# A change to a kernel

A Trainium2 kernel in raw Bass. Each change is traced through the code before it is run; then its result is given, and at the end why.

## The inputs

From the reference program:

~~~python
D_MODEL = 1024
BATCH = 1
SEQ = 256
DEPTH = 1
MEM_LEN = 256
HEAD_DIM = 64
LRU_WIDTH = D_MODEL // 2
LRU_BLOCKS = 8
LRU_BLOCK_W = LRU_WIDTH // LRU_BLOCKS
CONV_W = 4
LRU_C = 8.0
MOBA_HEADS = 4
MOBA_WIDTH = MOBA_HEADS * HEAD_DIM
MOBA_BLOCK = 256
MOBA_TOPK = 3
Q_CHUNK = 128
MEM_HEADS = 4
MEM_WIDTH = MEM_HEADS * HEAD_DIM
MIX_WIDTH = LRU_WIDTH + MOBA_WIDTH + MEM_WIDTH
IN_WIDTH = 2 * LRU_WIDTH + 3 * MOBA_WIDTH + MEM_WIDTH
D_FF = ((8 * D_MODEL // 3 + 127) // 128) * 128
NORM_EPS = 1e-6
DEPTH_2 = 2
CHUNK = 64
Q_BLOCK = 128
EPS = 1e-6
MAX_OFFSET = 4096
HG_HEADS = 4
HG_DK = 128
HG_DV = 128
HG_WIDTH = HG_HEADS * HG_DV
MLA_HEADS = 8
MLA_NOPE = 64
MLA_ROPE = 32
MLA_V = 64
MLA_Q_LORA = 384
MLA_KV_LORA = 256
MLA_DQK = MLA_NOPE + MLA_ROPE
MLA_WIDTH = MLA_HEADS * MLA_V
ROPE_BASE = 10000.0
N_EXPERTS = 16
N_GROUPS = 4
EXPERTS_PER_GROUP = N_EXPERTS // N_GROUPS
TOPK_GROUPS = 1
TOP_K = 2
D_EXPERT = 512
IN_COLS = int(sum(IN_SIZES))
_drawn_inputs = setup_inputs
def setup_inputs(seed=0):
    out = dict(first_inputs(seed))
    for name, value in second_inputs(seed + 1).items():
        if name != "x":
            out[name + "_2"] = value
    return out
def setup_inputs(seed=0):
    import zlib
    import numpy as np
    out = dict(_drawn_inputs(seed))
    spreads = {}
    factors = {'ffn1_norm': 3.167,
     'mix_norm': 4.784,
     'mem_norm': 8.0,
     'lru_a_b': 27.211,
     'lru_x_b': 21.348,
     'moba_q_norm': 6.528,
     'moba_k_norm': 4.124,
     'mem_q_norm': 5.165,
     'mem_k_norm': 8.0,
     'ffn2_norm': 3.191,
     'norm1_g_2': 4.068,
     'hg_lb_logits_2': 4.631,
     'hg_norm_g_2': 29.069,
     'q_norm_g_2': 21.704,
     'kv_norm_g_2': 19.268,
     'final_g_2': 8.724,
     'lru_conv_b': 3.359,
     'norm2_g_2': 8.0,
     'router_bias_2': 8.0}
    for name, (base, spread) in spreads.items():
        noise = np.random.default_rng([zlib.crc32(name.encode()), seed]).standard_normal(out[name].shape)
        drawn = base * np.exp(spread * noise) if base else spread * noise
        out[name] = __import__('jax').numpy.asarray(drawn.astype(out[name].dtype))
    for name, factor in factors.items():
        out[name] = (out[name] * factor).astype(out[name].dtype)
    return out
~~~

## The kernel

This version passes the check below. Parts that the changes do not touch are left out, as marked.

~~~python
from contextlib import ExitStack
import numpy as np
import concourse.bass as bass
from concourse import mybir
F32 = mybir.dt.float32
F32R = mybir.dt.float32r
I32 = mybir.dt.int32
U8 = mybir.dt.uint8
ALU = mybir.AluOpType
ACT = mybir.ActivationFunctionType
AX = mybir.AxisListType
P = 128
SEQ = 256
T = SEQ // P
D = 1024
# ... lines 16 to 25 left out
MH = 8
DQK = NOPE + ROPE
NE, NG, EPG, DE = 16, 4, 4, 512
# ... lines 29 to 43 left out
HALF, QUART = P // 2, P // 4
WIDE = (3, 6, 9, 12)
NARROW = tuple(p for p in range(1, NE) if p not in WIDE)
# ... lines 47 to 56 left out
def build(nc, a):
    ctx = ExitStack()
    with ctx:
        def sb(name, shape, dt=F32):
            return ctx.enter_context(nc.sbuf_tensor("sb_" + name, shape, dt))
        def sem(name):
            return ctx.enter_context(nc.semaphore(name))
        bank = [ctx.enter_context(nc.psum_tensor(f"bank{i}", [P, 512], F32)) for i in range(8)]
# ... lines 65 to 67 left out
        xn = sb("xn", [P, T, D])
# ... lines 69 to 73 left out
        gbc = sb("gbc", [P, D])
        ident = sb("ident", [P, P])
        ones = sb("ones", [P, P])
# ... lines 77 to 91 left out
        rope_t = sb("rope_t", [P, 12, T, 16])
        pos_i = sb("pos_i", [P, T], I32)
        ranks = sb("ranks", [P, 3, NE])
        rank = ranks[:, 0, :]
        router = sb("router", [P, KC, 32])
        rbias = sb("rbias", [P, NE])
        fits = sb("fits", [P, 8], I32)
        by_slot = sb("by_slot", [P, 8])
        w_slot = by_slot[:, 0:1]
# ... lines 101 to 106 stand in the diff
            n = int(np.prod(shape))
            assert at + n <= ARENA, (at, shape)
            v = arena[:, at:at + n]
# ... lines 110 to 189 left out
        diag = view(19008, KC, P)
# ... lines 191 to 218 left out
        put = rounded("put", 18432, SEQ)
# ... lines 220 to 224 left out
        ye_quarter = view(16384, SEQ)
        ahead = (view(8192, TILE), view(18688, TILE), view(20736, TILE), xn[:, :, :].rearrange("p t d -> p (t d)"))
        pick = rounded("pick", 22784, T, PICKS)
        rt = dist[:, :, :].rearrange("p t (a b) -> p (t a) b", b=T * NE)
        before = view(24096, P)
# ... lines 230 to 237 left out
        def slots_of(e):
            return P if e in WIDE else QUART if e in QUARTER else HALF
        def input_of(e):
            if e == 0:
# ... lines 242 to 247 stand in the diff
        def param(tile, name, ap, n):
            at = sum(v[2] for v in rows.values() if v[0] == tile)
            rows[name] = (tile, at, n)
# ... lines 251 to 342 left out
        tiles_used = sem("tiles_used")
# ... lines 344 to 360 left out
            if kind in (512, 1024):
                return w.rearrange("p (k n) -> p k n", n=kind)
            return w[:, 0:KC * kind].rearrange("p (k n) -> p k n", k=KC)
# ... lines 364 to 373 stand in the diff
            if e == 1 and kind in FIRST[0:4]:
                return 6 + FIRST.index(kind)
            if kind in ("d0", "d1"):
                return 6 * NE - 2 + ("d0", "d1").index(kind) if e == NE - 1 else 10 + 6 * (e - 1) + ORDER.index(kind)
            return 10 + 6 * (e - 2) + ORDER.index(kind)
        def wide_tile(kind, e):
            return 6 * WIDE.index(e) + FIRST.index(kind)
# ... lines 381 to 400 left out
        def _(sp):
# ... lines 402 to 405 left out
            def load(pos, src, i=0, step=RING):
                if not (isinstance(i, int) and pos < RING):
                    sp.wait_ge(tiles_used, step * i + (before_in_slot(pos) + 1))
# ... lines 409 to 419 left out
            for entry in stream:
# ... lines 421 to 424 left out
                if len(entry) == 4:
                    _, gate, up, down = entry
# ... lines 427 to 438 left out
                    def gate_up(p, e, i=0):
                        load(pos + tile_of("g0", p), half(gate, e, 0), i, STEP)
                        load(pos + tile_of("g1", p), half(gate, e, 1), i, STEP)
                        load(pos + tile_of("u1", p), half(up, e, 1), i, STEP)
                    def down_up(p, e, e_before, i=0):
                        load(pos + tile_of("u0", p), half(up, e, 0), i, STEP)
                        load(pos + tile_of("d0", p - 1), down_half(e_before, 0), i, STEP)
                        load(pos + tile_of("d1", p - 1), down_half(e_before, 1), i, STEP)
# ... lines 447 to 470 left out
                _, n, gate, up, down = entry
# ... lines 472 to 508 left out
            sp.dma_start(a["out"][0].rearrange("(t p) d -> p t d", p=P), xn[:, :, :]).then_inc(s["out_stored"], 16)
# ... lines 510 to 513 left out
            def link(ins):
                done[0] += 1
                ins.then_inc(s["pool_chain"], 1)
                pool.wait_ge(s["pool_chain"], done[0])
# ... lines 518 to 599 left out
        def _(act):
            A = act.activation
            def used(name):
                pos = place[name[0]] + name[1] if isinstance(name, tuple) else place[name]
                act.wait_ge(tiles_used, pos + 1)
# ... lines 605 to 615 left out
            def rows(t):
                norms[0] += 1
                act.wait_ge(s["inv"], norms[0])
                c = slice(512, D)
                A(xn[:, t, c], x[:, t, c], ACT.Copy, scale=stat[:, 4, t:t + 1]).then_inc(s["xn_act"], 1)
# ... lines 621 to 644 left out
            def every_token(l):
                pos0 = place[f"moe.{l}"]
                def step(e, i=0):
                    act.wait_ge(tiles_used, RING * i + (pos0 + tile_of("g1", e) + 1))
# ... lines 649 to 675 left out
            def split(name, after=None, halves=(0, 1)):
# ... lines 677 to 679 left out
                for half in halves:
                    c = slice(half * TILE // 2, (half + 1) * TILE // 2)
                    A(mix_hi(name)[:, c], ring[:, at % RING, c], ACT.Copy).then_inc(s["mix_hi"], 1)
            def ffn_begin(name, halves=(0, 1)):
                pos = place[name]
                act.wait_ge(ring_full[pos % RING], 16 * (pos // RING + 1))
                for half in halves:
                    c = slice(half * TILE // 2, (half + 1) * TILE // 2)
                    A(w_hi[:, 0, c], ring[:, pos % RING, c], ACT.Copy).then_inc(s["w_hi"], 1)
            def ffn(name, n, base, between=None):
                pos0 = place[name]
                def split(i, q):
                    act.wait_ge(ring_full[(pos0 + q) % RING], 16 * i + 16 * ((pos0 + q) // RING + 1))
                    if q >= 2:
                        act.wait_ge(tiles_used, RING * i + (pos0 + q - 1))
                    for half in range(2):
                        c = slice(half * TILE // 2, (half + 1) * TILE // 2)
                        A(w_hi[:, q % 2, c], ring[:, (pos0 + q) % RING, c], ACT.Copy).then_inc(s["w_hi"], 1)
                def silu(i, c):
                    p = c % 2
                    act.wait_ge(tiles_used, RING * i + (pos0 + ffn_pos(n, "gate", c) + 1))
# ... lines 701 to 703 left out
                def hidden(i, c):
                    act.wait_ge(s["product"], 2 * i + (base + c + 1))
                    A(hid_hi[:, c % 2, :], small_a[:, c % 2, :], ACT.Copy).then_inc(s["hid_hi"], 1)
# ... lines 707 to 725 left out
            def sparse(l):
                pos0 = place[f"moe.{l}"]
                def consumed(kind, e, i=0):
                    act.wait_ge(tiles_used, STEP * i + (pos0 + tile_of(kind, e) + 1))
                def hi(kind, e, i=0):
# ... lines 731 to 734 left out
                    else:
                        act.wait_ge(tiles_used, STEP * i + (pos0 + tile_of(FIRST[j % 6 + 3], e) + 1 - STEP))
                    for half in range(2):
                        c = slice(half * TILE // 2, (half + 1) * TILE // 2)
                        A(moe_hi[:, j % 3, c], ring[:, at % RING, c], ACT.Copy).then_inc(s["moe_hi"], 1)
# ... lines 740 to 743 left out
                def first_window():
                    act.wait_ge(s["routed"], l + 1)
                    act.wait_ge(s["w_psum"], NE * l)
                    A(pick_own.rearrange("p t (a s) -> p t a s", s=HALF),
                      pick[:, :, 0:HALF].bitcast(F32).unsqueeze(2).broadcast_to([P, T, P // HALF, HALF]),
                      ACT.Copy).then_inc(s["pick_own"], 1)
                def window(e, i=0):
                    off = act.value_load(order_i[0:1, 1, bass.ds(TURN * i + e, 1)], min_val=0, max_val=T * SEQ)
                    act.wait_ge(s["w_psum"], TURN * i + (NE * l + e))
                    if e in WIDE:
                        A(pick_own, pick[:, :, bass.ds(off, P)].bitcast(F32), ACT.Copy).then_inc(s["pick_own"], 1)
                        A(xw_parts[0][:, :, :], xg[:, :, bass.ds(off, P)], ACT.Copy)
                        A(xw_wide, xg[:, :, bass.ds(off, P)], ACT.Copy).then_inc(s["wide_in"], 1)
                    else:
                        n = slots_of(e)
                        A(pick_own.rearrange("p t (a s) -> p t a s", s=n),
                          pick[:, :, bass.ds(off, n)].bitcast(F32).unsqueeze(2).broadcast_to([P, T, P // n, n]),
                          ACT.Copy).then_inc(s["pick_own"], 1)
                        A(input_of(e), xg[:, :, bass.ds(off, n)], ACT.Copy).then_inc(s["narrow_in"], 1)
                def silu(e, i=0):
                    n = 4 * slots_of(e)
                    consumed("g1", e, i)
                    if e:
                        act.wait_ge(s["m_prod"], TURN * i + (NE * l + e))
                    A(small_a[:, 0, 0:n], bank[4][:, 0:n], ACT.Silu).then_inc(s["m_silu"], 1)
                def hid_high(e, i=0):
                    act.wait_ge(s["m_hidT"], TURN * i + (NE * l + e + 1))
                    if e in WIDE:
                        A(hidT_hi, bank[4][:, :], ACT.Copy).then_inc(s["m_hid_hi"], 1)
                    else:
                        A(hidT_quarter if e in QUARTER else hidT_half, bank[4][:, 0:4 * slots_of(e)], ACT.Copy).then_inc(s["m_hid_hi"], 1)
                def ye_high(e, i=0):
                    consumed("d1", e, i)
                    if e:
                        act.wait_ge(s["scattered"], TURN * i + (NE * l + e))
                    if e in WIDE:
                        for half in range(2):
                            ins = A(ye_parts[:, 0, half * 512:(half + 1) * 512], bank[6 + half][:, :], ACT.Copy)
                    elif e in QUARTER:
                        ins = A(ye_quarter, bank[6][:, 0:SEQ], ACT.Copy)
                    else:
                        ins = A(ye_half, bank[6][:, :], ACT.Copy)
                    ins.then_inc(s["ye_hi"], 1)
# ... lines 787 to 795 left out
                def half_behind_wide(e, i=0):
                    hi("d1", e - 1, i)
                    ye_high(e - 1, i)
                    window(e + 1, i)
# ... lines 800 to 807 stand in the diff
                        hi("u0", e + 1, i)
                    hid_high(e, i)
                first_window()
# ... lines 811 to 818 left out
                ye_high(0)
# ... lines 820 to 822 left out
                with act.Fori(0, (NE - 4) // TURN) as i:
                    quarter(2, i)
                    wide(3, i)
# ... lines 826 to 832 stand in the diff
                    ins = A(dst[:, r, :], src(r), ACT.Exp, bias=stat[:, 4, r:r + 1], scale=scale,
                            accum_out=stat[:, 5, r:r + 1])
                return ins
# ... lines 836 to 840 left out
            for r, name in enumerate(HEAD_GAINS[0:2]):
# ... lines 842 to 847 left out
            A(xn[:, 0, :], x[:, 0, :], ACT.Square, scale=D ** -0.5, accum_out=stat[:, 0, 0:1]).then_inc(s["sq"], 4)
# ... lines 849 to 872 left out
            A(v2[:, 1], two[2], ACT.Copy).then_inc(s["v_out"], 1)
# ... lines 874 to 890 left out
            A(v2[:, 0], two[2], ACT.Copy).then_inc(s["v_out"], 1)
# ... lines 892 to 926 left out
            A(mixT[:, 6:8, :], PT_BANK[1][0][:, :].rearrange("p (a c) -> p a c", a=2), ACT.Copy).then_inc(s["mix_heads"], 1)
# ... lines 928 to 930 left out
            A(ada_rows, bank[0][:, :], ACT.Copy).then_inc(s["ada_rows"], 1)
# ... lines 932 to 935 left out
            for l in range(LAYERS):
# ... lines 937 to 951 left out
                if l == 0:
                    act.wait_ge(s["ada_turned"], 3)
                    A(ada_rows, bank[3][:, :], ACT.Copy).then_inc(s["ada_rows"], 1)
# ... lines 955 to 1051 left out
                A(oaT_parts[0][:, :, :], oaT[:, :, :], ACT.Copy).then_inc(s["oaT_hi"], 1)
                for name, after in (("br_a1", "br_b1"), ("w_out1", "br_b1"), ("w_out2", "br_a0")):
                    split(f"{name}.{l}", after=f"{after}.{l}")
                for k in range(KC):
                    if k % 2 == 0:
                        act.wait_ge(s["mergedT"], 4 * l + k // 2 + 1)
                    ins = A(mT_parts[0][:, k, :], bank[4 + k // 2][:, (k % 2) * SEQ:(k % 2 + 1) * SEQ], ACT.Copy)
                    if k % 2:
                        ins.then_inc(s["mT_act"], 1)
                split(f"w_out3.{l}", after=f"br_a1.{l}")
# ... lines 1062 to 1068 stand in the diff
                    sparse(l)
                with act.Else():
                    every_token(l)
                    if l < LAYERS - 1:
                        for name, n in SLOT_COUNTS["act"]:
                            act.sem_inc(s[name], n)
            norm()
        @block.tensor
        def _(pe):
            mm, tr = pe.matmul, pe.transpose
            def landed(pos, i=0, step=1):
                if is_ahead(pos):
                    pe.wait_ge(ahead_full, 16 * AHEAD * sum(pos >= place[f"moe.{l}"] for l in range(LAYERS)))
                    return
# ... lines 1083 to 1089 stand in the diff
                    turns[0] += 1
                order = [(t, k) for t in range(T) for k in ks]
                if turns[0] == 1:
                    order = [(t, k) for k in ks for t in range(T)]
                for t, k in order:
                    pe.wait_ge(s["xn"], T * (turns[0] - 1) + t + 1 + (turns[0] > 1))
                    if k >= KC // 2:
                        pe.wait_ge(s["xn_act"], T * (turns[0] - 1) + t + 1)
                    c = slice(512 * (k // 4) + k % 4, 512 * (k // 4 + 1), 4) if by_row else slice(k * P, (k + 1) * P)
# ... lines 1099 to 1102 left out
            def turn_memory():
                pe.wait_ge(s["xn"], 1)
# ... lines 1105 to 1115 left out
            def by_feature(name, out, x_lo, turned=None):
# ... lines 1117 to 1128 left out
                ins.then_inc(tiles_used, 1)
            def by_token(name, out, x_lo):
# ... lines 1131 to 1137 left out
                ins.then_inc(tiles_used, 1)
            def rows_parts(name, l_parts, out, start, stop, half_done=None, by_quarter=False):
                w = (ring_tile(mix_hi(name).unsqueeze(1), 0, 1024), ring_tile(w_lo, ring_at(place[name]), 1024))
                pe.wait_ge(s["mix_lo"], split_no[name] + 1)
                if by_quarter:
# ... lines 1143 to 1150 left out
                    ins.then_inc(tiles_used, 1)
# ... lines 1152 to 1161 left out
                ins.then_inc(tiles_used, 1)
            def mem_product(name, out):
# ... lines 1164 to 1172 left out
                ins.then_inc(tiles_used, 1)
            def rows_product(pos, lhs, out, start, stop, i=0, by_quarter=False):
# ... lines 1175 to 1183 left out
                ins.then_inc(tiles_used, 1)
            def every_token(l):
                pos0 = place[f"moe.{l}"]
                def rows(kind, e, out, kh, i=0):
                    at = pos0 + tile_of(kind, e)
                    landed(at, i)
                    w = slot_view(at, 512)
                    for j in range(4):
                        for k in range(4):
                            ins = mm(out[j // 2][:, (j % 2) * SEQ:(j % 2 + 1) * SEQ], w[:, k, j * P:(j + 1) * P],
                                     hT[:, 4 * kh + k, :], start=kh == 0 and k == 0 and j % 2 == 0,
                                     stop=kh == 1 and k == 3, skip_group_check=True)
                    ins.then_inc(tiles_used, 1)
                def down(e, i=0, first=False, last=False):
                    pe.wait_ge(s[f"full_dve.{l}"], 2 * i + (2 * e + 4))
                    h = small_b[:, :, :].rearrange("p a (b s) -> p (a b) s", b=2)
                    for kh, kind in enumerate(("d0", "d1")):
                        rows_product(pos0 + tile_of(kind, e), h[:, 2 * kh:2 * kh + 2, :], acc, first and kh == 0, last and kh == 1, i)
                def gate_up(e, i=0):
                    rows("g0", e, bank[4:6], 0, i)
                    rows("g1", e, bank[4:6], 1, i)
                    rows("u1", e, bank[6:8], 1, i)
# ... lines 1206 to 1216 left out
            def ffn(name, n, base, turned):
                pos0 = place[name]
# ... lines 1219 to 1223 left out
                def first(i, c, early=False):
# ... lines 1225 to 1227 left out
                    for b, kind in enumerate(("gate", "up")):
# ... lines 1229 to 1239 left out
                        ins.then_inc(tiles_used, 1)
                def second(i, c, start=False, stop=False):
# ... lines 1242 to 1251 left out
                    ins.then_inc(tiles_used, 1)
# ... lines 1253 to 1267 left out
            def counts_by_position(l, out):
                pe.wait_ge(s["ranking"], 3 * l + 2)
                mm(out[:, 0:NE], ones[0:NE, :], turned_count[0:NE, :], start=True, stop=True).then_inc(s["ranking_rows"], 1)
            def sparse(l):
                pos0 = place[f"moe.{l}"]
# ... lines 1273 to 1291 left out
                def rows(kind, e, out, kh, i=0):
                    if e not in WIDE:
                        if e:
                            pe.wait_ge(s["narrow_in"], 2 * i + (len(NARROW) * l + NARROW.index(e) + 1))
                        else:
                            pe.wait_ge(s["xg_act"], (KC // 2) * l + 2 * kh + 2)
                            pe.wait_ge(s["xg_dve"], (KC // 2) * l + 2 * kh + 2)
                        w = whole(kind, e, 512, i)
                        m, xw = slots_of(e), input_of(e)
                        for k in range(4):
                            for c in range(P // m):
                                ins = mm(out[c * m:(c + 1) * m, 0:4 * m], xw[:, 4 * kh + k, :],
                                         w[:, k, c * 4 * m:(c + 1) * 4 * m], start=kh == 0 and k == 0, stop=kh == 1 and k == 3)
                        ins.then_inc(tiles_used, 1)
                        return
                    pe.wait_ge(s["wide_lo"], i + (len(WIDE) * l + WIDE.index(e) + 1))
                    w = parts(kind, e, 512, i)
                    for k in range(4):
                        for m, (xp, wp) in enumerate(PARTS):
                            ins = mm(out[:, :], xw_parts[xp][:, 4 * kh + k, 0:P], w[wp][:, k, :],
                                     start=kh == 0 and k == 0 and m == 0, stop=kh == 1 and k == 3 and m == 2)
                    ins.then_inc(tiles_used, 1)
                def weights(e, i=0):
                    pe.wait_ge(s["pick_own"], TURN * i + (NE * l + e + 1))
                    if e:
                        if e - 1 in WIDE:
                            pe.wait_ge(s["m_hid_lo"], i + (len(WIDE) * l + WIDE.index(e - 1) + 1))
                        else:
                            pe.wait_ge(s["m_hid_hi"], TURN * i + (NE * l + e))
                    for t in range(T):
                        own_weight = comb[:, t, bass.ds(TURN * i + e, 1)] if e else rt[:, 15, t * NE:t * NE + 1]
                        mm(bank[4][:, 0:1], pick_own[:, t, :], own_weight, start=t == 0, stop=t == T - 1)
                    for t in range(T):
                        ins = tr(bank[4][:, SEQ + t * P:SEQ + (t + 1) * P], pick_own[:, t, :], ident[:, :])
                    ins.then_inc(s["w_psum"], 1)
                def down(e, i=0):
                    pe.wait_ge(s["m_hid_hi"], TURN * i + (NE * l + e + 1))
                    if e not in WIDE:
                        if e in QUARTER:
                            for kh, kind in enumerate(("d0", "d1")):
# ... lines 1332 to 1337 left out
                                ins.then_inc(tiles_used, 1)
                            return
                        h = hidT_half.rearrange("p (j s) -> p j s", j=2)
                        for kh, kind in enumerate(("d0", "d1")):
# ... lines 1342 to 1346 left out
                            ins.then_inc(tiles_used, 1)
                        return
                    pe.wait_ge(s["m_hid_lo"], i + (len(WIDE) * l + WIDE.index(e) + 1))
                    h = [z.rearrange("p (k s) -> p k s", k=4) for z in (hidT_hi, hidT_lo)]
                    for kh, kind in enumerate(("d0", "d1")):
# ... lines 1352 to 1357 left out
                        ins.then_inc(tiles_used, 1)
                def scatter(e, i=0, first=False, last=False):
                    pe.wait_ge(s["put"], TURN * i + (NE * l + e + 1))
                    pe.wait_ge(s["ye_hi"], TURN * i + (NE * l + e + 1))
                    if e in WIDE:
                        pe.wait_ge(s["ye_lo"], i + (len(WIDE) * l + WIDE.index(e) + 1))
                    if e in QUARTER:
                        for n in range(2):
                            for t in range(T):
# ... lines 1367 to 1373 stand in the diff
                                ins.then_inc(s["put_round"], 1)
                                pe.wait_ge(s["put_round"], i + (len(QUARTER) * l + QUARTER.index(e) + 1))
                        ins.then_inc(s["scattered"], 1)
                        return
                    for t in range(T):
                        if e in WIDE:
                            for hl in range(2):
                                for half in range(2):
                                    ins = mm(acc[2 * t + half][:, :], put[:, t * P:(t + 1) * P], ye_parts[:, hl, half * 512:(half + 1) * 512],
                                             start=first and hl == 0, stop=last and hl == 1)
                        else:
                            for c in range(2):
                                ins = mm(acc[2 * t + c][:, :], put_narrow[e % TURN][c * HALF:(c + 1) * HALF, t * P:(t + 1) * P],
                                         ye_half[c * HALF:(c + 1) * HALF, :], start=first, stop=last)
                    ins.then_inc(s["scattered"], 1)
                def turn_hidden(e, i=0):
                    pe.wait_ge(s["m_prod"], TURN * i + (NE * l + e + 1))
                    for j in range(slots_of(e) // QUART):
                        ins = tr(bank[4][:, j * P:(j + 1) * P], hid[:, j * P:(j + 1) * P], ident[:, :])
                    ins.then_inc(s["m_hidT"], 1)
                def gate_up(e, i=0):
                    pe.wait_ge(s["put"], TURN * i + (NE * l + e + 1))
# ... lines 1396 to 1407 stand in the diff
                weights(0)
                pe.wait_ge(s["xg_dve"], (KC // 2) * l + 1)
                rows("u0", 0, bank[5], 0)
                gate_up(0)
                for t in range(T):
                    ins = tr(bank[0][0:NE, t * P:(t + 1) * P], rt[:, 15, t * NE:(t + 1) * NE], ident[:, :])
                ins.then_inc(s["comb_turned"], 1)
                turn_hidden(0)
# ... lines 1416 to 1420 left out
                down(0)
                rows("u0", 1, bank[5], 0)
                pe.wait_ge(s["comb_out"], 2 * (l + 1))
                weights(1)
                gate_up(1)
                scatter(0, first=True)
                turn_hidden(1)
# ... lines 1428 to 1435 stand in the diff
                pe.sem_inc(s["acc_quarter"], 1)
            def ada_sums(l, out):
                pe.wait_ge(s["ada_sum"], ADA_OPS * (l + 1))
                for n, (row, half) in enumerate((4 * q + r, half) for q in range(3) for half in range(2) for r in range(4)):
# ... lines 1440 to 1450 left out
            def keep_clock(n, out=bank[7]):
                for _ in range(n):
                    mm(out[:, :], ones[:, :], x[:, 0, 0:512], start=True, stop=True)
            def gate_rows(run, out):
                pe.wait_ge(s["diag"], run)
# ... lines 1456 to 1470 left out
            pe.wait_ge(s["product"], n1)
# ... lines 1472 to 1556 left out
            for l in range(LAYERS):
# ... lines 1558 to 1587 left out
                for n in range(2):
# ... lines 1589 to 1595 left out
                    ins.then_inc(tiles_used, 1)
# ... lines 1597 to 1736 left out
                keep_clock(3)
                pe.wait_ge(s["member"], run)
                pe.wait_ge(s["slot_patterns"], run)
                member = rt[:, 14, :]
                pe.wait_ge(s["gbc"], 2 * l + 2)
                twice = member[:, 0:NE].unsqueeze(1).broadcast_to([P, 2, NE])
                mm(bank[1][:, NE:3 * NE].rearrange("p (a e) -> p a e", a=2), ones[:, :], twice, start=True, stop=False,
# ... lines 1744 to 1756 stand in the diff
                    for t in range(T):
                        ins = tr(bank[2][0:NE, t * P:(t + 1) * P], rt[:, 15, t * NE:(t + 1) * NE], ident[:, :])
                    ins.then_inc(s[f"full_pe.{l}"], 1)
# ... lines 1760 to 1767 left out
                    pe.sem_inc(s["acc_quarter"], 4)
                    if l < LAYERS - 1:
                        for name, n in SLOT_COUNTS["pe"]:
                            pe.sem_inc(s[name], n)
# ... lines 1772 to 1774 left out
        def _(v):
            done = [0]
            def link(ins):
                done[0] += 1
                ins.then_inc(s["dve_chain"], 1)
                v.wait_ge(s["dve_chain"], done[0])
            ts, tt, stt, cp = v.tensor_scalar, v.tensor_tensor, v.scalar_tensor_tensor, v.tensor_copy
            M, AD = ALU.mult, ALU.add
            def used(name):
                v.wait_ge(tiles_used, place[name] + 1)
# ... lines 1785 to 1800 left out
            def mean_square(t):
                squares[0] += 1
                roots[0] += 1
                v.wait_ge(s["sq"], 2 * squares[0])
                stt(stat[:, 2, t:t + 1], stat[:, 0, t:t + 1], EPS, stat[:, 1, t:t + 1], AD, AD).then_inc(s["ms"], 1)
            def scale_of(t):
# ... lines 1807 to 1815 left out
                ts(xn[:, t, c], x[:, t, c], inv, None, M).then_inc(s["xn"], 1)
# ... lines 1817 to 1841 left out
            def every_token(l):
                pos0 = place[f"moe.{l}"]
                def step(e, i=0):
                    v.wait_ge(s[f"full_act.{l}"], i + (e + 2))
                    v.wait_ge(tiles_used, RING * i + (pos0 + tile_of("u1", e) + 1))
# ... lines 1847 to 1856 left out
                v.wait_ge(tiles_used, pos0 + 6 * NE)
# ... lines 1858 to 1889 left out
            def ffn(name, n, base, between=()):
                pos0 = place[name]
# ... lines 1892 to 1898 left out
                def product(i, c):
                    p = c % 2
                    v.wait_ge(s["silu"], 2 * i + (base + c + 1))
                    v.wait_ge(tiles_used, RING * i + (pos0 + ffn_pos(n, "up", c) + 1))
                    tt(small_a[:, p, :], small_a[:, p, :], bank[5 + 2 * p][:, :], M).then_inc(s["product"], 1)
# ... lines 1904 to 1952 left out
            def sparse(l):
                pos0 = place[f"moe.{l}"]
                def lo(kind, e, i=0):
                    slot, j = ring_at(pos0 + tile_of(kind, e)) % RING, wide_tile(kind, e)
                    for half in range(2):
                        v.wait_ge(s["moe_hi"], 12 * i + (12 * len(WIDE) * l + 2 * j + half + 1))
# ... lines 1959 to 1965 left out
                def wide_input(e, i=0):
                    v.wait_ge(s["wide_in"], i + (len(WIDE) * l + WIDE.index(e) + 1))
                    tt(xw_parts[1][:, :, :], xw_wide, xw_parts[0][:, :, :].bitcast(F32), ALU.subtract).then_inc(s["wide_lo"], 1)
                def weights(e, i=0):
                    v.wait_ge(s["w_psum"], TURN * i + (NE * l + e + 1))
                    tt(w_slot, bank[4][:, 0:1], valid[:, bass.ds(TURN * i + e, 1)], M).then_inc(s["w_slot"], 1)
                    cp(put[:, :] if e in WIDE else put_narrow[e % TURN], bank[4][:, SEQ:2 * SEQ]).then_inc(s["put"], 1)
                def product(e, i=0):
                    n = 4 * slots_of(e)
                    v.wait_ge(s["w_slot"], TURN * i + (NE * l + e + 1))
                    v.wait_ge(s["m_silu"], TURN * i + (NE * l + e + 1))
                    v.wait_ge(tiles_used, STEP * i + (pos0 + tile_of("u1", e) + 1))
                    stt(hid[:, 0:n], small_a[:, 0, 0:n], w_slot, bank[5][:, 0:n], M, M).then_inc(s["m_prod"], 1)
# ... lines 1979 to 1984 stand in the diff
                        c = slice(half * 512, (half + 1) * 512)
                        ins = tt(ye_parts[:, 1, c], bank[6 + half][:, :], ye_parts[:, 0, c].bitcast(F32), ALU.subtract)
                    ins.then_inc(s["ye_lo"], 1)
                def wide(e, i=0):
                    weights(e, i)
# ... lines 1990 to 1992 left out
                    product(e, i)
# ... lines 1994 to 2000 left out
                def quarter(e, i=0):
                    weights(e, i)
                    if e + 1 in WIDE:
                        wide_input(e + 1, i)
                    product(e, i)
                    if e + 1 in WIDE:
                        lo("u0", e + 1, i)
# ... lines 2008 to 2010 left out
                product(0)
# ... lines 2012 to 2015 left out
                weights(1)
                product(1)
                with v.Fori(0, (NE - 4) // TURN) as i:
                    quarter(2, i)
# ... lines 2020 to 2026 stand in the diff
                v.wait_ge(s["acc_quarter"], quarters[0])
            def add_to_x(scale, whole_done, out=acc):
                for t, half in ((0, 0), (0, 1), (1, 0), (1, 1)):
                    if t and half:
                        mean_square(0)
                        whole_done()
                    else:
# ... lines 2034 to 2039 stand in the diff
                        mean_square(0)
                        whole_done()
                    else:
                        quarter_done()
                    c = slice(half * 512, (half + 1) * 512)
                    link(tt(xn[:, t, c], acc[2 * t + half][:, :], gbc[:, c], M))
                    tt(x[:, t, c], x[:, t, c], xn[:, t, c], AD).then_inc(s["x"], 1)
# ... lines 2047 to 2054 left out
            def gate_diag(l, c0):
                tt(diag[:, :, :], ident[:, :].unsqueeze(1).broadcast_to([P, KC, P]),
                   modc[:, l, c0:c0 + KC].unsqueeze(2).broadcast_to([P, KC, P]), M).then_inc(s["diag"], 1)
            def gate_copy(run, scale, src):
# ... lines 2059 to 2061 left out
                ins.then_inc(s["gbc"], 1)
# ... lines 2063 to 2105 left out
            def memory_rows():
                v.wait_ge(s["mem_in"], 16)
                normalise(memx, memn).then_inc(s["xn"], 1)
            n1 = DFF // FB
            ffn("ffn1", n1, 0, (memory_rows,))
            add_to_x(0.5, lambda: v.wait_ge(tiles_used, place["ffn1"] + 3 * n1))
# ... lines 2112 to 2179 left out
            tt(rows_.rearrange("p (r c) -> p r c", c=HD), qk_flat.rearrange("p (r c) -> p r c", c=HD),
               stat[:, 3, 0:32].unsqueeze(2).broadcast_to([P, 32, HD]), M).then_inc(s["mix_step_dve"], 1)
# ... lines 2182 to 2241 left out
            add_to_x(0.5, lambda: v.wait_ge(tiles_used, place["ffn2"] + 3 * n1))
            scale = DK ** -0.5
            v.wait_ge(s["patterns"], 2)
            for l in range(LAYERS):
# ... lines 2246 to 2356 left out
                for n, L in enumerate(LEVELS):
# ... lines 2358 to 2373 left out
                    if 4 <= n < 7:
                        v.wait_ge(s["mla_s"], 3 * l + n - 3)
                        if n == 4:
                            scores, r0 = p_first, 0
# ... lines 2378 to 2380 left out
                        else:
                            h0 = 4 * (n - 5)
                            scores, r0 = p_second[:, h0:h0 + 4, :], MH + h0
# ... lines 2384 to 2388 left out
                        negative_max(scores, r0, MH if n == 4 else 4, DQK ** -0.5).then_inc(s["mla_max"], 1)
# ... lines 2390 to 2419 left out
                tt(oa_flat.rearrange("p (r c) -> p r c", c=P), oa_flat.rearrange("p (r c) -> p r c", c=P),
                   stat[:, 3, 0:8].unsqueeze(2).broadcast_to([P, 8, P]), M).then_inc(s["oa_rows"], 1)
# ... lines 2422 to 2442 left out
                for t in range(T):
# ... lines 2444 to 2451 left out
                    tt(merged[:, t, :], merged[:, t, :], xn[:, t, :], AD).then_inc(s["merged"], 1)
# ... lines 2453 to 2464 left out
                v.wait_ge(s["gbc"], 2 * l + 1)
                add_gated_to_x(lambda: used(f"w_out3.{l}"))
                both_scales()
                v.wait_ge(s["xn"], 2 * (5 + 2 * l) + 1)
                v.wait_ge(s["xn_act"], 2 * (5 + 2 * l))
                cp(as_rows(xn_parts[0][:, :, :]), by_row(xn[:, :, :])).then_inc(s["xn_hi"], 1)
                turn(6 + 2 * l, hT, lambda k: modp[:, 1, k:k + 1], lambda k: modp[:, 0, k:k + 1])
# ... lines 2472 to 2478 stand in the diff
                def rg(n):
                    return rt[:, n, :].rearrange("p (g e) -> p g e", e=EPG)
                link(tt(r(1), r(0), rbias[:, :].unsqueeze(1).broadcast_to([P, T, NE]), AD))
                b_ = rg(1)
                p6 = rt[:, 2:4, :].rearrange("p a b -> p (a b)")[:, 0:6 * T * NG].rearrange("p (g k) -> p g k", k=6)
# ... lines 2484 to 2496 left out
                mx = rt[:, 6, 0:T]
                gsel = rt[:, 7, 0:T * NG].rearrange("p (t g) -> p t g", t=T)
                first_best(gs, NG, rank[:, 0:NG], mx, gsel, rt[:, 8, 0:T * NG].rearrange("p (t g) -> p t g", t=T))
                gm = rt[:, 7, 0:T * NG].unsqueeze(2).broadcast_to([P, T * NG, EPG])
                link(tt(rg(9), rg(1), gm, M))
                link(ts(rt[:, 7, 0:T * NG], rt[:, 7, 0:T * NG], -1.0, -NEG, AD, M))
                link(tt(rg(9), rg(9), gm, AD))
                first_best(r(9), NE, rank[:, :], mx, r(10), r(11))
                link(stt(r(12), r(10), 2 * NEG, r(9), M, AD))
                first_best(r(12), NE, rank[:, :], mx, r(13), r(11))
                tt(r(14), r(13), r(10), AD).then_inc(s["member"], 1)
                v.wait_ge(s["member"], run)
# ... lines 2509 to 2516 stand in the diff
                v.max(most, count[:, 1:NE])
                link(v.tensor_tensor_scan(off_f[:, 0, :], ones[:, 0:NE], count, 0.0, M, AD))
                tt(rt[:, 5, 8:9], most[:, len(WIDE):len(WIDE) + 1], count[:, 0:1], ALU.max)
                ts(rt[:, 5, 16:16 + NE - 1], count[:, 1:NE], float(QUART), None, ALU.is_gt)
                link(tt(off_f[:, 1, :], off_f[:, 0, :], count, ALU.subtract))
                v.tensor_reduce(rt[:, 5, 10:11], rt[:, 5, 16:16 + NE - 1], AX.X, AD)
                ts(rt[:, 5, 9:10], most[:, 0:1], float(P), None, ALU.is_le)
                link(stt(rows3(own), rows3(bank[1][:, 0:2 * NE]), 1.0, off_f[:, 1:2, :].broadcast_to([P, T, NE]), AD, AD))
                link(stt(rt[:, 5, 11:12], rt[:, 5, 10:11], float(len(WIDE) + N_HALF), rt[:, 5, 9:10], ALU.is_le, M))
                stt(fits[:, 0:1], rt[:, 5, 8:9], float(HALF), rt[:, 5, 11:12], ALU.is_le, M).then_inc(s["fits"], 1)
# ... lines 2527 to 2553 left out
                with v.Else():
                    cp(sel[0:NE, :, :], turned_order[0:NE, :].unsqueeze(2).broadcast_to([NE, NE, P]))
# ... lines 2556 to 2559 left out
                        ins = cp(cb[:, 2 * n:2 * n + 2, :].rearrange("p a b -> p (a b)"), bank[n][:, :])
                    ins.then_inc(s[f"full_dve.{l}"], 1)
                    v.wait_ge(s[f"full_dve.{l}"], 2)
# ... lines 2563 to 2572 stand in the diff
            v.wait_ge(s["small_loads"], SMALL_IN + 16)
            tt(xn[:, :, :], xn[:, :, :], fin.unsqueeze(1).broadcast_to([P, T, D]), M).then_inc(s["out_ready"], 1)
_INS = ["x", "mem", "ffn1_norm", "ffn1_w_in", "ffn1_w_out", "mix_norm", "mem_norm", "w_in", "lru_conv_w", "lru_conv_b",
# ... lines 2576 to 2592 left out
~~~

## The check

Each version is built for the chip and then run in the instruction-level simulator with its race detector on. The run must end, and the outputs must be finite and agree with the reference within bounds. A version can fail by a data race, a semaphore race, a deadlock, NaN or inf, wrong values, a read of memory that it has not written, or a refusal by the build. The simulator fills memory that was never written with NaN and refuses most reads of bytes that still belong to an earlier tile.

## Change 1, to the kernel above

~~~diff
--- before.py
+++ after.py
@@ -101,6 +101,7 @@
         slot_col = by_slot[:, 4:5]
         slot_pat = sb("slot_pat", [P, NE])
         valid = sb("valid", [P, NE])
+        gate_quarters = sb("gate_quarters", [P, SEQ])
         arena_at = nc.sbuf_base
         arena = sb("arena", [P, ARENA])
         def view(at, *shape):
@@ -242,6 +243,7 @@
                 return xg[:, :, 0:HALF]
             return xw_half if e not in QUARTER else xw_last if e == NE - 1 else xw_quarter
         acc = bank[0:4]
+        QUARTERS = ((0, 0), (0, 1), (1, 0), (1, 1))
         IN_BANK = [bank[n] for n in (4, 5, 0, 1, 2, 3, 6, 7)]
         two = [b[:, :].rearrange("p (a c) -> p a c", a=2) for b in bank]
         rows, row_loads = {}, []
@@ -364,10 +366,10 @@
         MIX_STEP = dict(lru_xb=1, qkn=2, qk_dve=3, mem_pT_out=4, lru_m2=5, mix_lru=6)
         SLOT_COUNTS = dict(
             act=(("xg_act", KC // 2), ("moe_hi", 12 * len(WIDE)), ("pick_own", NE),
-                 ("wide_in", len(WIDE)), ("narrow_in", len(NARROW)), ("m_silu", NE), ("m_hid_hi", NE), ("ye_hi", NE)),
+                 ("wide_in", len(WIDE)), ("narrow_in", len(NARROW)), ("m_silu", NE), ("m_hid_hi", NE), ("ye_hi", NE - 2)),
             pe=(("gathered", KC), ("comb_turned", 2), ("w_psum", NE), ("m_hidT", NE), ("scattered", NE), ("put_round", len(QUARTER))),
             v=(("xg_dve", KC // 2), ("moe_lo", 6 * len(WIDE)), ("wide_lo", len(WIDE)), ("comb_out", 2), ("w_slot", NE),
-               ("m_prod", NE), ("m_hid_lo", len(WIDE)), ("put", NE), ("ye_lo", len(WIDE))))
+               ("m_prod", NE), ("m_hid_lo", len(WIDE)), ("put", NE), ("ye_lo", len(WIDE)), ("ye_hi", 2), ("weighed", 1)))
         def tile_of(kind, e):
             if e == 0:
                 return FIRST.index(kind)
@@ -800,8 +802,8 @@
                     silu(e, i)
                     hid_high(e, i)
                 def quarter(e, i=0):
-                    ye_high(e - 1, i)
                     if e < NE - 1:
+                        ye_high(e - 1, i)
                         window(e + 1, i)
                     silu(e, i)
                     if e + 1 in WIDE:
@@ -826,7 +828,6 @@
                     half_behind_wide(4, i)
                 quarter(14)
                 quarter(15)
-                ye_high(15)
             def softmax_exp(event, run, src, dst, rows_, scale):
                 act.wait_ge(s[event], run)
                 for r in rows_:
@@ -1062,7 +1063,9 @@
                 norm()
                 turn(6 + 2 * l, hT, lambda k: modp[:, 1, k:k + 1], lambda k: modp[:, 0, k:k + 1])
                 act.wait_ge(s["logits"], run)
-                A(rt[:, 0, :], bank[2][:, 0:T * NE], ACT.Sigmoid).then_inc(s["scores"], 1)
+                A(rt[:, 0, :], bank[2][:, 0:T * NE], ACT.Sigmoid).then_inc(s["router_act"], 1)
+                act.wait_ge(s["router_pe"], 2 * run)
+                A(gate_quarters[:, :], bank[0][:, 0:SEQ], ACT.Copy).then_inc(s["router_act"], 1)
                 act.wait_ge(s["fits"], run)
                 fits_ = act.value_load(fits[0:1, 0:1], min_val=0, max_val=1)
                 with act.If(fits_):
@@ -1083,7 +1086,6 @@
                 at = ring_at(pos)
                 pe.wait_ge(ring_full[at % RING], 16 * step * i + 16 * (at // RING + 1))
             PARTS = ((0, 0), (0, 1), (1, 0))
-            QUARTERS = ((0, 0), (0, 1), (1, 0), (1, 1))
             turns = [0]
             def turn(ks=range(KC), by_row=False):
                 if ks[0] == 0:
@@ -1367,7 +1369,7 @@
                                 for half in range(2):
                                     c = 2 * half + n
                                     ins = mm(acc[2 * t + half][:, n * SEQ:(n + 1) * SEQ], put_narrow[e % TURN][c * QUART:(c + 1) * QUART, t * P:(t + 1) * P],
-                                             ye_quarter[c * QUART:(c + 1) * QUART, :], start=first, stop=last and n == 1)
+                                             ye_quarter[c * QUART:(c + 1) * QUART, :], start=first and n == 0, stop=last and n == 1)
                                     if last and n == 1 and (t, half) != QUARTERS[-1]:
                                         ins.then_inc(s["acc_quarter"], 1)
                             if n == 0:
@@ -1396,12 +1398,12 @@
                     rows("g0", e, bank[4], 0, i)
                     rows("g1", e, bank[4], 1, i)
                     rows("u1", e, bank[5], 1, i)
-                def expert(e, i=0):
+                def expert(e, i=0, group_ends=False):
                     rows("u0", e, bank[5], 0, i)
                     weights(e, i)
                     down(e - 1, i)
                     gate_up(e, i)
-                    scatter(e - 1, i)
+                    scatter(e - 1, i, last=group_ends)
                     turn_hidden(e, i)
                 gather()
                 pe.wait_ge(s["xg_act"], (KC // 2) * l + 1)
@@ -1428,8 +1430,14 @@
                 with pe.Fori(0, (NE - 4) // TURN) as i:
                     for e in (2, 3, 4):
                         expert(e, i)
-                expert(14)
-                expert(15)
+                expert(14, group_ends=True)
+                rows("u0", 15, bank[5], 0)
+                weights(15)
+                down(14)
+                gate_up(15)
+                pe.wait_ge(s["weighed"], 2 * l + 2)
+                scatter(14, first=True)
+                turn_hidden(15)
                 down(NE - 1)
                 scatter(NE - 1, last=True)
                 pe.wait_ge(s["scattered"], NE * (l + 1))
@@ -1744,13 +1752,16 @@
                    skip_group_check=True)
                 mm(bank[1][:, 0:2 * NE], before, member, start=False, stop=False, skip_group_check=True)
                 mm(bank[1][:, 2 * NE:3 * NE], ones[:, :], member[:, NE:2 * NE], start=False, stop=True, skip_group_check=True)\
-                    .then_inc(s["counts"], 1)
-                keep_clock(2)
+                    .then_inc(s["router_pe"], 1)
+                for c in range(4):
+                    ins = mm(bank[0][c * QUART:(c + 1) * QUART, 0:SEQ], ones[:, 0:QUART], diag[:, 2 * c:2 * c + 2, :], start=True, stop=True)
+                ins.then_inc(s["router_pe"], 1)
                 order_rows(l, bank[3])
                 counts_by_position(l, bank[7])
                 keep_clock(2, bank[6])
                 pe.wait_ge(s["fits"], run)
-                pe.wait_ge(s["combine"], run)
+                pe.wait_ge(s["router_act"], 2 * run)
+                pe.wait_ge(s["weighed"], 2 * l + 1)
                 fits_ = pe.value_load(fits[0:1, 0:1], min_val=0, max_val=1)
                 with pe.If(fits_ < 1):
                     pe.wait_ge(s["ranking"], 3 * l + 3)
@@ -1979,6 +1990,11 @@
                 def hid_low(e, i=0):
                     v.wait_ge(s["m_hid_hi"], TURN * i + (NE * l + e + 1))
                     tt(hidT_lo, bank[4][:, :], hidT_hi.bitcast(F32), ALU.subtract).then_inc(s["m_hid_lo"], 1)
+                def ye_gated(e):
+                    v.wait_ge(s["router_act"], 2 * l + 2)
+                    v.wait_ge(tiles_used, pos0 + tile_of("d1", e) + 1)
+                    v.wait_ge(s["scattered"], NE * l + e)
+                    tt(ye_quarter, bank[6][:, 0:SEQ], gate_quarters[:, :], M).then_inc(s["ye_hi"], 1)
                 def ye_low(e, i=0):
                     v.wait_ge(s["ye_hi"], TURN * i + (NE * l + e + 1))
                     for half in range(2):
@@ -2020,7 +2036,19 @@
                     wide(3, i)
                     half_behind_wide(4, i)
                 quarter(14)
-                quarter(15)
+                v.wait_ge(s["scattered"], NE * l + 14)
+                for n, (t, half) in enumerate(QUARTERS):
+                    ins = tt(xn[:, t, half * 512:(half + 1) * 512], acc[n][:, :], gbc[:, half * 512:(half + 1) * 512], M)
+                ins.then_inc(s["weighed"], 1)
+                weights(15)
+                v.wait_ge(s["weighed"], 2 * l + 2)
+                for t, half in QUARTERS:
+                    c = slice(half * 512, (half + 1) * 512)
+                    ins = tt(x[:, t, c], x[:, t, c], xn[:, t, c], AD)
+                link(ins)
+                ye_gated(14)
+                product(15)
+                ye_gated(15)
             quarters = [0]
             def quarter_done():
                 quarters[0] += 1
@@ -2034,6 +2062,13 @@
                         quarter_done()
                     xs = x[:, t, half * 512:(half + 1) * 512]
                     stt(xs, out[2 * t + half][:, :], scale, xs, M, AD).then_inc(s["x"], 1)
+            def add_whole_to_x():
+                for t, half in ((0, 0), (0, 1), (1, 0), (1, 1)):
+                    if t and half:
+                        mean_square(0)
+                    quarter_done()
+                    c = slice(half * 512, (half + 1) * 512)
+                    tt(x[:, t, c], x[:, t, c], acc[2 * t + half][:, :], AD).then_inc(s["x"], 1)
             def add_gated_to_x(whole_done):
                 for t, half in ((0, 0), (0, 1), (1, 0), (1, 1)):
                     if t and half:
@@ -2472,7 +2507,7 @@
                 gate_copy(2 * l + 2, 1.0, bank[0:2])
                 v.wait_ge(s["logit_groups"], run)
                 cp(small_a[:, 0, 0:SEQ], bank[3][:, 0:SEQ]).then_inc(s["logit_rows"], 1)
-                v.wait_ge(s["scores"], run)
+                v.wait_ge(s["router_act"], 2 * l + 1)
                 v.wait_ge(s["slot_patterns"], run)
                 def r(n):
                     return rt[:, n, :].rearrange("p (t e) -> p t e", t=T)
@@ -2509,8 +2544,8 @@
                 link(tt(r(13), r(14), r(0), M))
                 link(v.tensor_reduce(mx, r(13), AX.X, AD))
                 link(v.reciprocal(mx, mx))
-                tt(r(15), r(13), mx.unsqueeze(2).broadcast_to([P, T, NE]), M).then_inc(s["combine"], 1)
-                v.wait_ge(s["counts"], run)
+                tt(r(15), r(13), mx.unsqueeze(2).broadcast_to([P, T, NE]), M).then_inc(s["weighed"], 1)
+                v.wait_ge(s["router_pe"], 2 * l + 1)
                 rows3 = lambda z: z.rearrange("p (t e) -> p t e", t=T)
                 count = bank[1][:, 2 * NE:3 * NE]
                 most = rt[:, 5, 0:8]
@@ -2563,10 +2598,13 @@
                     v.wait_ge(s["xn_lo"], run)
                     v.wait_ge(s[f"full_act.{l}"], 1)
                     every_token(l)
+                    for q in range(4):
+                        c = slice(q % 2 * 512, (q % 2 + 1) * 512)
+                        link(tt(acc[q][:, :], acc[q][:, :], gbc[:, c], M))
                     if l < LAYERS - 1:
                         for name, n in SLOT_COUNTS["v"]:
                             v.sem_inc(s[name], n)
-                add_gated_to_x(quarter_done)
+                add_whole_to_x()
             both_scales()
             v.wait_ge(s["xn"], 17)
             v.wait_ge(s["xn_act"], 16)
~~~

### Trace

1. The hunks in order.
 - A new SBUF tile `gate_quarters` [P, 256] is added.
 - `QUARTERS` moves to build scope.
 - `SLOT_COUNTS` gives ACT `ye_hi` NE-2 and gives DVE `ye_hi` 2 and `weighed` 1.
 - ACT `quarter` skips `ye_high` at e=15, and the trailing `ye_high(15)` goes.
 - The sigmoid increments `router_act`, and a second ACT copy moves bank 0 to `gate_quarters`.
 - In `scatter`, the quarter form gets `start=first and n == 0`.
 - PE `expert` gets `group_ends`, and expert 15 is written out with a wait on `weighed`.
 - PE router: `counts` becomes `router_pe`, four matmuls of `diag` into bank 0 replace `keep_clock(2)`, and the `combine` wait becomes waits on `router_act` and `weighed`.
 - DVE gains `ye_gated`, and its tail flushes acc through xn into x.
 - `add_whole_to_x` is new, and the dense branch multiplies acc by gbc in place.

2. `ye_hi` now has two incrementers. ACT runs `ye_high` for experts 0 to 13 (quarter(14) does 13, quarter(15) none), which is 14 increments. DVE adds 15 and 16. Could PE's wait for 15 be met by the wrong one? `ye_gated(14)` first has `v.wait_ge(s["scattered"], NE * l + e)` with e=14, so scatter(13) is complete, and that scatter itself waited for `ye_hi` 14. The order is fixed. The totals 14+2 match `SLOT_COUNTS`.

3. The tail is run by hand for l=0.
 - PE `expert(14)` ends with scatter(13, last=True) and turn_hidden(14). It then does rows u0, weights(15), down(14), and gate_up(15), which waits for `put` 16.
 - DVE after quarter(14) waits for `scattered` 14, reads acc 0..3 into xn, raises `weighed` to 2, and runs weights(15), which gives `put` 16.
 - PE waits for `weighed` 2, then scatter(14) waits for `ye_hi` 15. `ye_gated(14)` needs only down(14)'s tiles and `scattered` 14, both earlier on PE.
 - product(15) needs `m_silu` 16. ACT silu(15) needs g1 of expert 15 and `m_prod` 15. turn_hidden(15) follows.
 - down(15) overwrites bank 6 only after scatter(14) has seen `ye_hi` 15, so the bank 6 read is finished.
 - No cycle appears.

4. PSUM bits. Scatter(14, first=True) at n=0 writes columns 0:256 of each acc bank with start, over 128 partitions. The Trainium skill's PSUM page says a `first_mm` matmul clears the bits of the whole 2 KiB bank on the quadrants written, so n=1 with start False finds columns 256:512 clear and overwrites. Scatter(15) then accumulates. `put_round` keeps the two row tiles apart. Scatter(13) takes the half form, since expert 4 and its likes are `half_behind_wide`, so it raises no `acc_quarter`. Scatter(15) gives three increments and the `sem_inc` a fourth, against four `quarter_done` calls in `add_whole_to_x`.

5. The gate layout. Row block c of `ye_quarter` feeds `acc[2 * t + half]` at n with c = 2*half+n, that is model columns 256c to 256c+255. The new matmul sums `diag[:, 2*c:2*c+2, :]` over partitions, which gives gate entries 256c onward in partitions 32c to 32c+31. These agree. M=32 at partition 32c is a legal column tile, and each start stays in its own quadrant.

6. Bank 0 and the router semaphores. PE waits for `gbc` 2l+2 before the counts, so `gate_copy`'s read of banks 0 and 1 is over. ACT waits for `router_pe` 2*run before its copy, and PE waits for `router_act` 2*run before any later use of bank 0. DVE's wait for `router_pe` 2l+1 is met only by the counts, since PE matmuls complete in order. `weighed` gets one from the weights and one from the flush per layer, so PE's 2l+1 and 2l+2 are distinct.

7. The flush uses xn, which is also the fourth `ahead` weight buffer. Could PE still be reading it? The `scattered` 14 wait puts DVE behind all of the early expert matmuls, which finish in order. x is read by `keep_clock` only before `sparse`. DVE reads xn back after `weighed` 2l+2, and `link(ins)` orders the x sums. This access is ordered.

8. Operands. `ye_gated`, the flush and the dense multiply each take one PSUM input and one SBUF input in fp32, which is legal on VectorE. The dense multiply follows DVE's wait for `pos0 + 6 * NE` tiles. The creation of `s[...]` is left out, so the new names are not judged.

9. The new `diag` reads remain. Who owns these bytes at that moment? `diag = view(19008, KC, P)` covers arena columns 19008 to 20031 (8*128 = 1024). `ahead` holds `view(18688, TILE)` and `view(20736, TILE)`. The step 20736-18688 is 2048, and xn viewed as a tile is 2*1024 = 2048, so TILE is 2048. The second ahead buffer is therefore 18688 to 20735 and contains all of `diag`. SP's DMA fills it with expert weights, counted by `ahead_full`.

10. Before the change, the last reader of `diag` in a layer was `gate_rows` for run 2l+2. Its products are finished once `gbc` reaches 2l+2, which precedes the logits copy, the sigmoid and the whole routing chain on DVE. After the change PE reads `diag` again behind `pe.wait_ge(s["member"], run)` and after the counts matmuls.

11. Does anything hold the ahead DMA until the new read ends? SP's waits before the ahead loads are left out. The diff has no SP hunk, and the first new signals that follow the `diag` reads, `router_pe` 2*run and `router_act` 2*run, are awaited by ACT, PE and DVE alone. SP waits on none of the renamed semaphores, or their names would have changed there. `is_ahead` tiles are awaited by `landed` in both branches, so the loads run whichever branch is chosen. Even a wait for `fits` would not order the read, because `fits` needs only `router_pe` 2l+1, raised before the four matmuls. A wait on a later PE event, such as `ranking_rows` or `gathered`, or on a signal that follows one, would, and likely that would defeat loading ahead.

12. If the DMA lands first, `gate_quarters` holds sums of weights, so experts 14 and 15 would be gated wrongly too. The race detector reports the unordered pair whatever the values.

13. Weighing: the counts, banks, bits and tail order close. The `diag` read against the DMA into the ahead buffer at 18688 is closed by no printed line, and its lifetime was stretched past its former release. Unseen SP waits leave some doubt. The forecast is a data race between the router's new matmuls and the prefetch DMA.

Verdict before the run: it fails with a data race (chance of passing: 35 in 100).

### Result

The version deadlocked.

~~~text
DeadlockException: Deadlock detected!
simulate(): machine quiescent with 35 timeline(s) still parked — deadlock:
  core 0 I-12223: parked on SemWait { wait: SyncWait { sync_type: semaphore, id: 254, ant_name: Some("dve_chain"), wait_mode: sem_ge_imm, wait_value: Some(192), wait_reg: None }, receive_overhead_ns: 7 }
  core 0 I-1386: parked on SemWait { wait: SyncWait { sync_type: semaphore, id: 114, ant_name: Some("x"), wait_mode: sem_ge_imm, wait_value: Some(24), wait_reg: None }, receive_overhead_ns: 35 }
[cut]
~~~

## Trying a fix

The uncut lines show `dve_chain` awaited at 192 and `x` at 24. `link` raises `done[0]` while the kernel is built, so calls in both branches count, yet only one branch runs. The change put one `link(ins)` in the tail of `sparse` and four `link` calls in `v.Else()`. After both, `done[0]` is five higher; the sparse path posts one increment, the dense path four. On the sparse path the next `link` waits for four increments more than can arrive: 188 against 192. DVE stops, so the fourth quarter of a sixth addition, likely layer 1's `add_gated_to_x`, never brings `x` to 24. Both branches must post equally many increments and await the same values. The dense multiplies touch separate banks, so one link on the last suffices, with the sparse branch's count taken back first.

~~~diff
--- before.py
+++ after.py
@@ -2599,7 +2599,9 @@
                     v.wait_ge(s[f"full_act.{l}"], 1)
                     every_token(l)
+                    done[0] -= 1
                     for q in range(4):
                         c = slice(q % 2 * 512, (q % 2 + 1) * 512)
-                        link(tt(acc[q][:, :], acc[q][:, :], gbc[:, c], M))
+                        ins = tt(acc[q][:, :], acc[q][:, :], gbc[:, c], M)
+                    link(ins)
                     if l < LAYERS - 1:
                         for name, n in SLOT_COUNTS["v"]:
~~~

Either branch now posts exactly one `dve_chain` increment and awaits the same value, and `done[0]` leaves the pair of branches one higher. Later links in layer 1 can therefore be met, and `x` can reach 24. The single dense link relies on the last multiply covering the earlier three, as the sparse tail already does. The remaining risk is a fault in layer 1 that the deadlock hid, such as the late `diag` read beside the ahead loads. Chance of passing: 83 in 100.

The patched version passed the check.

The pass confirms that the build-time count and the increments agree along the arm or arms that ran; no message names them, so the dense multiplies' single link is not proven alone, and the patched version was not run on a chip. The patch cures the fault. It gives up no part of the change and drops three waits between multiplies on separate banks. "188 against 192" assumes that the sparse arm ran; in the dense arm, DVE would park at its first `link`, one increment short. Parts of both arms are left out, so "exactly one" counts only the links that the change and the patch put there.

## Why change 1 failed

The rule comes from the code. `link` fixes its awaited value while the kernel is built, and building emits both arms of the `fits` branch while the machine runs one. Each arm must therefore post enough increments for every value that it awaits, and both must post equally many where later links follow. The arms need not await the same values, as the try says: a plain increment could make up the shorter arm. Before the change the printed tail of `sparse` and the printed dense arm held no `link`, so these lines could not unbalance the count.

A chip would hang too (not run): the Trainium skill's page "Debugging Trainium Hangs" names unsatisfiable semaphore waits as a cause.

The trace in hindsight. Step 7 relied on "`link(ins)` orders the x sums" and never recounted `dve_chain`. Step 8 checked the operands of "the dense multiply" without noticing its four links. Step 13's "the counts, banks, bits and tail order close" is false for the same reason. The printed `done[0] += 1` beside `v.wait_ge(s["dve_chain"], done[0])`, with the added links standing in the two arms, shows the shortfall of 4 or 1 before any run.

Step 3's "`ye_gated(14)` needs only down(14)'s tiles and `scattered` 14" is false: it also waits for `router_act` 2l+2, which ACT posts before the branch, and on DVE it stands behind `link(ins)`, a wait that the hand run left out.

Step 6's "`weighed` gets one from the weights and one from the flush per layer" holds only in the sparse arm; the dense arm relies on the `SLOT_COUNTS` entry.

Steps 9 to 13 forecast a race on `diag`. The overlap of 19008 to 20031 with 18688 to 20735 is right arithmetic. The missing order was inferred from SP's absence from the diff and from "that would defeat loading ahead", which no line proves. The patched version keeps those `diag` matmuls and its run under the race detector reported no race, so the forecast race did not occur in the check.

To carry over. When a change adds a call to a helper that counts semaphore increments in a Python variable, check whether the call stands inside a runtime `If`, `Else` or loop. Recount the semaphore along each path and at the first wait after it.
